# A change to a kernel

A Trainium2 kernel in raw Bass. Each change is traced through the code before it is run; then its result is given, and at the end why.

## The inputs

From the reference program:

~~~python
D_MODEL = 1024
BATCH = 1
SEQ = 256
DEPTH = 1
HEAD_DIM = 64
BLOCK_Q = 128
N_SB_HEADS = 4
DIL_PATTERNS = ((128, 1), (512, 4), (2048, 16))
N_DIL_GROUPS = len(DIL_PATTERNS)
N_DIL_HEADS = 4
N_FOX_HEADS = 4
N_DIFF_HEADS = 4
DIFF_QK_DIM = HEAD_DIM // 2
N_BRANCH = 4
BRANCH_WIDTH = 4 * HEAD_DIM
D_FF = 4 * D_MODEL
RMS_EPS = 1e-6
N_ALIBI = N_DIL_GROUPS * N_DIL_HEADS + N_DIFF_HEADS
SB_W = N_SB_HEADS * HEAD_DIM
DIL_W = N_DIL_GROUPS * N_DIL_HEADS * HEAD_DIM
FOX_W = N_FOX_HEADS * HEAD_DIM
DIFF_QK_W = N_DIFF_HEADS * 2 * DIFF_QK_DIM
DIFF_V_W = N_DIFF_HEADS * HEAD_DIM
GATE_W = N_BRANCH * D_MODEL
SPLIT_SIZES = (SB_W,) * 3 + (DIL_W,) * 3 + (FOX_W,) * 3 + (N_FOX_HEADS,) + (DIFF_QK_W, DIFF_QK_W, DIFF_V_W) + (GATE_W,)
D_IN = sum(SPLIT_SIZES)
SPLIT_OFFSETS = tuple(sum(SPLIT_SIZES[:i + 1]) for i in range(len(SPLIT_SIZES) - 1))
DEPTH_2 = 2
N_A_LAYERS = DEPTH_2 // 2
N_B_LAYERS = DEPTH_2 - N_A_LAYERS
RET_HEADS = 4
RET_CHUNK = 128
NSA_HEADS = 16
def setup_inputs(seed=0):
    out = dict(first_inputs(seed))
    for name, value in second_inputs(seed + 1).items():
        if name != "x":
            out[name + "_2"] = value
    return out
def setup_inputs(seed=0):
    import zlib
    import numpy as np
    out = dict(_drawn_inputs(seed))
    spreads = {}
    factors = {'lambda_q2': 3.128, 'lambda_k2': 2.994}
    for name, (base, spread) in spreads.items():
        noise = np.random.default_rng([zlib.crc32(name.encode()), seed]).standard_normal(out[name].shape)
        drawn = base * np.exp(spread * noise) if base else spread * noise
        out[name] = __import__('jax').numpy.asarray(drawn.astype(out[name].dtype))
    for name, factor in factors.items():
        out[name] = (out[name] * factor).astype(out[name].dtype)
    return out
~~~

## The kernel

This version passes the check below. Parts that the changes do not touch are left out, as marked.

~~~python
from contextlib import ExitStack
import numpy as np
import concourse.bass as bass
from concourse import mybir
F32 = mybir.dt.float32
F32R = mybir.dt.float32r
ALU = mybir.AluOpType
ACT = mybir.ActivationFunctionType
AX_X = mybir.AxisListType.X
P = 128
SEQ = 256
D = 1024
KT = D // P
TT = SEQ // P
HD = 64
CW = 256
# ... lines 17 to 21 left out
N_CMP, CMP_LEN, CMP_STRIDE, CMP_HIDDEN = 15, 32, 16, 256
# ... lines 23 to 31 left out
START = {}
N_CHUNKS = 0
for _name, _n in PHASES:
    START[_name] = N_CHUNKS
# ... lines 36 to 39 left out
GROUP = {}
_g = 0
for _name, _n in PHASES:
    GROUP[_name] = _g
# ... lines 44 to 68 left out
def build(nc, io):
    with ExitStack() as ctx:
        def sb(name, shape, dt=F32, where=None):
            return (where or ctx).enter_context(nc.sbuf_tensor(name, shape, dt))
        def sem(name):
            return ctx.enter_context(nc.semaphore(name))
# ... lines 75 to 78 left out
        hh = sb("hh", [P, KT, SEQ], F32R)
        hl = sb("hl", [P, KT, SEQ], F32R)
        ident = sb("ident", [P, P])
# ... lines 82 to 91 left out
        w2k = sb("w2k", [P, 2, HD])
        w2v = sb("w2v", [P, 2, HD])
# ... lines 94 to 97 left out
        diff_g = sb("diff_g", [P, HD])
        negmax = sb("negmax", [P, 8, 8])
        rowsum = sb("rowsum", [P, 8, 8])
# ... lines 101 to 114 left out
        q_b, k_b = arena_after(upper, ("q_b", [HD, 2, 4, SEQ], F32), ("k_b", [HD, 2, 4, SEQ], F32))
# ... lines 116 to 130 left out
        (ksw, vsw, nbias, cbias, ys2, relb, hot, stripsb, kct, vct, peb, hidc, pe_in, gate_n, o_n, gate_f) = arena(
            ("ksw", [HD, 2, GROUPS, SEQ], F32), ("vsw", [P, 2, TT, CW], F32), ("nbias", [P, 16, SEQ], F32),
            ("cbias", [P, TT, 16, N_CMP], F32), ("ys2", [P, TT, D], F32), ("relb", [33, 16], F32),
            ("hot", [33, 384], F32), ("stripsb", [16, 384], F32), ("kct", [HD, 60], F32),
            ("vct", [N_CMP, GROUPS, HD], F32), ("peb", [P, 2, 2], F32), ("hidc", [P, 2, 2, 60], F32),
            ("pe_in", [P, 2, 16, 2], F32), ("gate_n", [P, TT, 48], F32), ("o_n", [P, TT, CW], F32),
            ("gate_f", [48, SEQ], F32))
        after_nsa = 47 * 1024
        nq, ns, npt = arena_after(after_nsa, ("nq", [HD, 4, 4, SEQ], F32), ("ns", [P, 2, 6 * CW], F32),
                                  ("npt", [P, 3, 512], F32))
# ... lines 141 to 147 left out
        acc = [ctx.enter_context(nc.psum_tensor(f"acc{i}", [P, 512], F32)) for i in range(2)]
        aux = ctx.enter_context(nc.psum_tensor("aux", [P, 6, 512], F32))
# ... lines 150 to 184 left out
        wg_ready, cb_out = sem("wg_ready"), sem("cb_out")
        gath, cmp_raw, cmp_turned, cmp_b, cmp_hid, cmp_kv, kct_out = (sem("gath"), sem("cmp_raw"), sem("cmp_turned"), sem("cmp_b"),
                                                                 sem("cmp_hid"), sem("cmp_kv"), sem("kct_out"))
        ng_mm, ng_out = sem("ng_mm"), sem("ng_out")
        n_scores, n_sout, n_max, n_exp, n_turn, n_pt, n_pv, n_o = (sem("n_scores"), sem("n_sout"), sem("n_max"), sem("n_exp"),
                                                                   sem("n_turn"), sem("n_pt"), sem("n_pv"), sem("n_o"))
        nys_ready, nys_turned, nys_hi, nys_lo = sem("nys_ready"), sem("nys_turned"), sem("nys_hi"), sem("nys_lo")
        y_out = sem("y_out")
        def group_out(engine, g):
            g = g if isinstance(g, At) else At(g)
# ... lines 195 to 202 stand in the diff
            return b // 3, b % 3
        def backwards(ap):
            return ap[:, :, :, ::-1]
        def split_hi(act, c):
            c = c if isinstance(c, At) else At(c)
            if c.it is None and c.const >= N_CHUNKS:
                return
            s = c.mod(SLOTS)
            wait(act, full[s], (c.div(SLOTS) + 1) * 16)
            wait(act, mm_done, c - (SLOTS - 1))
            nc.scalar.activation(wh[:, s, :], raw[:, s, :], ACT.Copy).then_inc(hi_ready, 1)
        def split_lo(dve, c):
            c = c if isinstance(c, At) else At(c)
            if c.it is None and c.const >= N_CHUNKS:
                return
            s = c.mod(SLOTS)
            wait(dve, hi_ready, c + 1)
            nc.vector.tensor_tensor(wl[:, s, :], raw[:, s, :], wh[:, s, :].bitcast(F32),
                                    ALU.subtract).then_inc(lo_ready, 1)
        def take(pe, c):
            wait(pe, lo_ready, c + 1)
        def claim(pe, g):
            wait(pe, acc_out[g.mod(2)], g.div(2))
            return acc[g.mod(2)]
        def mm(*args, start=False, stop=False):
            return nc.tensor.matmul(*args, start=start, stop=stop)
        def product_t(pe, c, g, ah, al, ready=None):
            c, g = (c if isinstance(c, At) else At(c)), (g if isinstance(g, At) else At(g))
            take(pe, c)
            bank, s = claim(pe, g), c.mod(SLOTS)
            for sub in range(2):
                out = bank[:, sub * SEQ:(sub + 1) * SEQ]
                for k in range(KT):
                    if ready and sub == 0:
                        pe.wait_ge(*ready(k))
                    cols = slice(k * CW + sub * P, k * CW + (sub + 1) * P)
                    mm(out, wh[:, s, cols], ah[:, k, :], start=(k == 0))
                    mm(out, wh[:, s, cols], al[:, k, :])
                    last = mm(out, wl[:, s, cols], ah[:, k, :], stop=(k == KT - 1))
            last.then_inc(mm_done, 1)
        def product_n(pe, c, g, ah, al, k0=0, nk=KT, total=KT, ready=None):
# ... lines 244 to 247 left out
            bank, s = acc[g.mod(2)], c.mod(SLOTS)
# ... lines 249 to 269 left out
        def norm_pool(pool, n):
            for t in range(TT):
                pool.wait_ge(squares, TT * n + t + 1)
                nc.gpsimd.tensor_scalar(means[:, t:t + 1], sums[:, t:t + 1], 1.0 / D, EPS, ALU.mult, ALU.add
# ... lines 274 to 278 left out
        def norm_dve_diagonals(dve, n):
            for t in range(TT):
                dve.wait_ge(rstd_ready, TT * n + t + 1)
                nc.vector.tensor_scalar(scale_d[:, t, :], ident[:], rstd[:, t:t + 1], None,
                                        ALU.mult).then_inc(diag_ready, 1)
        def norm_pe(pe, m):
            for t in range(TT):
                pe.wait_ge(diag_ready, TT * m + t + 1)
                for k in range(KT):
                    c0 = (k % 2) * SEQ + t * P
                    tr = mm(aux[:, k // 2, c0:c0 + P], x[:, t, k * P:(k + 1) * P], scale_d[:, t, :], start=True, stop=True)
                    if t == TT - 1 and k % 2:
                        tr.then_inc(turned, 1)
        def norm_act_hi(act, n, count, slot, dst):
            for k in range(KT):
                if k % 2 == 0:
                    act.wait_ge(turned, 4 * n + k // 2 + 1)
                nc.scalar.activation(dst[:, k, :], aux[:, k // 2, (k % 2) * SEQ:(k % 2 + 1) * SEQ], ACT.Copy,
# ... lines 297 to 310 left out
        def _(sp):
            for t in range(TT):
                sp.dma_start(x[:, t, :], io["x"][t * P:(t + 1) * P]).then_inc(x_in[t], 16)
            sp.dma_start(ident[:], io["ident"]).then_inc(const_in, 16)
# ... lines 315 to 333 left out
        def _(pool):
# ... lines 335 to 349 left out
            g.tensor_scalar(small[:, 0, :], small[:, 1, :], 1.0 / HD, EPS, ALU.mult, ALU.add).then_inc(rstd_step, 1)
# ... lines 351 to 353 left out
            for n in range(1, 3):
                for j in range(4):
# ... lines 356 to 359 left out
                    g.tensor_tensor(a, a, b, ALU.add).then_inc(mix_sum, 1)
# ... lines 361 to 376 left out
            for h in range(RET_HEADS):
                for i in range(2):
# ... lines 379 to 384 left out
                    g.tensor_tensor(dst[:, 1, :], ra[:, 1, 0, :], ra[:, 0, 1, :], ALU.add).then_inc(rot_out, 1)
# ... lines 386 to 418 left out
            pool.wait_ge(ng_mm, 1)
# ... lines 420 to 438 left out
        def _(act):
# ... lines 440 to 446 left out
            def forget_act():
                act.wait_ge(dve_step, 2)
                a.activation(lam[:, 2:4], lam[:, 0:2], ACT.Exp).then_inc(act_step, 1)
# ... lines 450 to 452 left out
                a.activation(fz[:, 1], fz[:, 1], ACT.Exp, scale=-1.0).then_inc(f_e, 1)
                act.wait_ge(f_e, 2)
                a.activation(fz[:, 1], fz[:, 1], ACT.Ln, bias=1.0).then_inc(f_e, 1)
# ... lines 456 to 475 left out
            def v_out(p):
# ... lines 477 to 479 left out
                a.activation(v_b[:, p % 2].rearrange("p t n -> p (t n)"), acc[g % 2][:],
                             ACT.Copy).then_inc(acc_out[g % 2], 1)
            def exps(b):
                if b == 0:
# ... lines 484 to 487 left out
                    a.activation(t, t, ACT.Exp, scale=-1.0).then_inc(sb_l, 1)
                    act.wait_ge(sb_l, 2)
                    a.activation(t, t, ACT.Ln, bias=1.0).then_inc(sb_l, 1)
                    return
                act.wait_ge(probs_max, 2 * b)
                for t in range(TT):
                    for h in range(4):
                        w = P * (t + 1)
                        lo = h * P if t == 0 else 512 + h * SEQ
                        ins = a.activation(s_b1[:, lo:lo + w], s_b1[:, lo:lo + w], ACT.Exp,
                                           bias=negmax[:, b, 4 * t + h:4 * t + h + 1],
                                           accum_out=rowsum[:, b, 4 * t + h:4 * t + h + 1])
                ins.then_inc(probs_ready, 1)
            def pt_out(b):
                for j in range(3):
                    act.wait_ge(probs_turned, 3 * b + j + 1)
                    a.activation(pt_b1[:, j, :], aux[:, (3, 4, 0)[j], :], ACT.Copy).then_inc(pt_ready, 1)
            for p in range(6):
# ... lines 506 to 510 left out
                if p == 1:
                    act.wait_ge(sb_e, 1)
                    a.activation(s_b1[:], s_b1[:], ACT.Exp).then_inc(probs_ready, 1)
# ... lines 514 to 520 left out
                if p == 4:
                    act.wait_ge(sb_c, 1)
                    a.activation(small[:, 2:5, :], small[:, 2:5, :], ACT.Exp).then_inc(act_step, 1)
# ... lines 524 to 546 left out
            for k in range(KT):
                if k % 2 == 0:
                    act.wait_ge(ys_turned, k // 2 + 1)
                a.activation(ysh1[:, k, :], aux[:, k // 2, (k % 2) * SEQ:(k % 2 + 1) * SEQ], ACT.Copy).then_inc(ys_hi, 1)
            for i in range(4):
                split_hi(act, START["branch"] + i + 3)
            for j in range(4):
                act.wait_ge(mix_ready, j + 1)
                a.activation(hh[:, 2 * j:2 * j + 2, :], gate[:, 2 * j:2 * j + 2, :], ACT.Copy).then_inc(norm_hi, 1)
            for i in range(4):
                split_hi(act, START["out"] + i + 3)
# ... lines 558 to 560 left out
            def hi_part(n, slot, dst):
                m = n if n < 3 else n - 1
                for k in range(KT):
                    if k % 2 == 0:
                        act.wait_ge(turned, 4 * m + k // 2 + 1)
                    a.activation(dst[:, k, :], aux[:, k // 2, (k % 2) * SEQ:(k % 2 + 1) * SEQ], ACT.Copy,
# ... lines 567 to 570 left out
            norm(1, 4, 1, hh, x_after("out"))
            with act.Fori(0, 4) as it:
                for s in range(4):
# ... lines 574 to 576 left out
                    split_hi(act, c + 3)
                    wait(act, mm_done, c + 1)
                    a.activation(r1[:, s % 2, 0].rearrange("p a n -> p (a n)"), acc[g.mod(2)][:], ACT.Relu
                                 ).then_inc(acc_out[g.mod(2)], 1)
                    wait(act, sq_ready, n + 1)
                    a.activation(hid1h[:, bass.ds((n * 2).value, 2), :], r1[:, s % 2, 1], ACT.Copy).then_inc(hid_hi, 1)
            for i in range(16):
                split_hi(act, START["down"] + i + 3)
            norm_act_squares(act, 2, x_after("down"))
            norm(3, 0, 2, hh, lambda t: [(first_done, t + 1)])
            for h in range(RET_HEADS):
                c0, g0 = START["ret"] + 6 * h, GROUP["ret"] + 6 * h
                for i in range(6):
                    split_hi(act, c0 + i + 3)
                    g = g0 + i
                    if i in (2, 3):
                        act.wait_ge(mm_done, c0 + i + 1)
                        wait(act, ro_done, 2 * h)
                        a.activation(rv[:, :, (i - 2) * CW:(i - 1) * CW],
                                     acc[g % 2][:].rearrange("p (t n) -> p t n", t=2), ACT.Copy).then_inc(acc_out[g % 2], 1)
                    if i in (4, 5):
                        act.wait_ge(mm_done, c0 + i + 1)
                        wait(act, ro_y, 2 * h)
                        a.activation(rg[:, :, (i - 4) * CW:(i - 3) * CW],
                                     acc[g % 2][:].rearrange("p (t n) -> p t n", t=2), ACT.Silu).then_inc(acc_out[g % 2], 1)
# ... lines 602 to 607 left out
                for kk in range(4):
                    if kk % 2 == 0:
                        act.wait_ge(ry_turned, 2 * h + kk // 2 + 1)
                    a.activation(yth[:, 4 * h + kk, :], aux[:, 1 + kk // 2, (kk % 2) * SEQ:(kk % 2 + 1) * SEQ],
                                 ACT.Copy).then_inc(yt_hi, 1)
            def post(n, name, per, junk):
                c0, g0 = START[name], GROUP[name]
                for cb in range(4):
                    for i in range(per):
                        split_hi(act, c0 + per * cb + i + 3)
# ... lines 618 to 620 left out
                    for t in range(TT):
                        a.activation(junk[:, t, 0:CW], acc[g % 2][:, t * CW:(t + 1) * CW], ACT.Square, scale=D ** -0.5,
                                     accum_out=psums[:, t, cb:cb + 1]
                                     ).then_inc(post_sq, 1)
            def ffn_act(layer):
                name = f"ffn_in_{layer}"
                n0 = 16 + FFN_KT * layer
                def one(c, g, n, s, tile, first):
                    split_hi(act, c + 3)
                    wait(act, mm_done, c + 1)
                    a.activation(fsil[:, s % 2, :], acc[g.mod(2)][:, 0:SEQ], ACT.Silu).then_inc(sil_out, 1)
                    group_out(act, g)
                    a.activation(hid2h[:, tile, :], ft[:, s % 2:s % 2 + 1, :], ACT.Copy).then_inc(hid_hi, 1)
# ... lines 634 to 640 left out
            norm(4, 0, 3, hh, lambda t: [(post_done, t + 1)])
# ... lines 642 to 644 left out
            for slot, dst in ((6, kvh), (4, hh)):
                for k in range(KT):
# ... lines 647 to 650 left out
                    a.activation(dst[:, k, :], aux[:, k // 2, (k % 2) * SEQ:(k % 2 + 1) * SEQ], ACT.Copy,
                                 scale=gains[:, slot, k:k + 1]).then_inc(norm_hi, 1)
            for i in range(6):
                split_hi(act, START["kv"] + i + 3)
                if i == 1:
                    act.wait_ge(ng_mm, 1)
                    a.activation(gate_f[:].rearrange("p (t n) -> p t n", t=2),
                                 aux[0:48, 0, 0:SEQ].rearrange("p (t n) -> p t n", t=2)[:, :, ::-1],
                                 ACT.Sigmoid).then_inc(ng_out, 1)
            for i in range(4):
# ... lines 661 to 686 stand in the diff
                for half in range(2):
                    ins = a.activation(nq[:, i].rearrange("p (s h) (t n) -> p s h t n", h=2, t=2)[:, :, half],
                                       backwards(bank[HD * half:HD * half + HD, :]
# ... lines 690 to 702 stand in the diff
                if k % 2 == 0:
                    act.wait_ge(nys_turned, k // 2 + 1)
                a.activation(ysh2[:, k, :].rearrange("p (t n) -> p t n", t=2), turned_back(k), ACT.Copy).then_inc(nys_hi, 1)
            post(2, "nsa_out", 1, o_n)
            norm(6, 0, 5, hh, lambda t: [(post_done, 2 * TT + t + 1)])
            ffn_act(1)
            post(3, "ffn_out_1", 3, ft)
        @block.vector
        def _(dve):
            v = nc.vector
            steps = [0]
            def chain(ins):
                steps[0] += 1
                ins.then_inc(dve_step, 1)
                dve.wait_ge(dve_step, steps[0])
            dve.wait_ge(const_in, 16 * 2)
            norm_dve_diagonals(dve, 0)
            split_lo(dve, 0)
            norm_dve_lo(dve, 0, 0, hl, hh)
            for c in range(1, AHEAD):
                split_lo(dve, c)
            dve.wait_ge(table_in, 16 * 7)
            chain(v.tensor_tensor(lamp[:], lams[:, 0:4:2, :], lams[:, 1:4:2, :], ALU.mult))
            chain(v.tensor_reduce(lam[:, 0:2], lamp[:], AX_X, ALU.add))
# ... lines 727 to 729 left out
            def forget_z():
                dve.wait_ge(f_done, 1)
                v.tensor_scalar(fz[:, 0], aux[0:4, 4, 0:SEQ], b_f[:, 0:1], -1.0, ALU.add, ALU.mult).then_inc(f_in, 1)
            def forget_sums():
                dve.wait_ge(f_e, 3)
                chain(v.scalar_tensor_tensor(fz[:, 0], fz[:, 0], 0.0, fz[:, 1], ALU.max, ALU.add))
                chain(v.tensor_tensor_scan(cum[:, 1], fz[:, 0], fz[:, 0], 0.0, ALU.add, ALU.max))
                v.tensor_scalar(cum[:, 0], cum[:, 1], -1.0, None, ALU.mult).then_inc(cum_out, 1)
                dve.wait_ge(act_step, 1)
                chain(v.tensor_tensor(lam[:, 4:5], lam[:, 2:3], lam[:, 3:4], ALU.subtract))
                chain(v.tensor_scalar(lam[:, 5:6], lam[:, 4:5], LAMBDA_INIT, -1.0, ALU.add, ALU.mult))
            def k_out(p):
# ... lines 742 to 744 left out
                bank = acc[g % 2]
                if p < 5:
                    for half in range(2):
                        ins = v.tensor_copy(k_b[:, p % 2].rearrange("p (s h) n -> p s h n", h=2)[:, :, half, :],
                                            bank[HD * half:HD * half + HD, :].rearrange("p (s n) -> p s n", s=2))
# ... lines 750 to 759 left out
            def softmax_in(b):
# ... lines 761 to 763 left out
                bias = bias_b[:, b % 2]
                chain(v.tensor_tensor(heads(s_b1[:, 0:512]), heads(aux[:, 0, :]), bias[:, :, P:SEQ], ALU.add))
                ins = v.tensor_tensor(s_b1[:, 512:1536].rearrange("p (h n) -> p h n", h=4),
                                      aux[:, 1:3, :].rearrange("p a (h n) -> p (a h) n", h=2), bias, ALU.add)
                ins.then_inc(scores_out, 1)
                dve.wait_ge(scores_out, b + 1)
                if b == 0:
                    t = pt_b1[:].rearrange("p a n -> p (a n)")
                    dve.wait_ge(sb_l, 3)
                    chain(v.scalar_tensor_tensor(t, s_b1[:], 0.0, t, ALU.max, ALU.add))
                    for tt in range(TT):
                        for h in range(4):
                            w = P * (tt + 1)
                            lo = h * P if tt == 0 else 512 + h * SEQ
                            seg = t[:, lo:lo + w][:, ::-1]
                            ins = v.tensor_tensor_scan(seg, seg, seg, 0.0, ALU.add, ALU.max)
                    chain(ins)
                    v.tensor_tensor(s_b1[:], s_b1[:], t, ALU.subtract).then_inc(sb_e, 1)
                    return
                v.tensor_reduce(negmax[:, b, 0:4], heads(s_b1[:, 0:512]), AX_X, ALU.max, negate=True).then_inc(probs_max, 1)
                v.tensor_reduce(negmax[:, b, 4:8], heads(s_b1[:, 512:1536]), AX_X, ALU.max, negate=True).then_inc(probs_max, 1)
            def cols(ap, branch):
                return ap[:, :, branch * CW:(branch + 1) * CW].rearrange("p t (h d) -> p t h d", h=4)
            def per_row(c):
                return c.rearrange("p (t h a) -> p t h a", t=2, a=1).broadcast_to([P, 2, 4, HD])
# ... lines 789 to 792 left out
            def attn_out(b):
# ... lines 794 to 798 left out
                elif b == 4:
                    chain(v.reciprocal(coef[:, 4, :], rowsum[:, 4, :]))
                    v.tensor_tensor(cols(ys1, 2), o_bank(), per_row(coef[:, 4, :]), ALU.mult).then_inc(o_out, 1)
                elif b == 5:
                    chain(v.reciprocal(coef[:, 5, :], rowsum[:, 5, :]))
                    v.tensor_tensor(og_of(0), o_bank(), per_row(coef[:, 5, :]), ALU.mult).then_inc(o_out, 1)
                else:
                    chain(v.reciprocal(coef[:, 6, :], rowsum[:, 6, :]))
                    chain(v.tensor_scalar(coef[:, 7, :], coef[:, 6, :], lam[:, 5:6], None, ALU.mult))
                    v.tensor_tensor(og_of(1), o_bank(), per_row(coef[:, 7, :]), ALU.mult).then_inc(o_out, 1)
            def dilated():
# ... lines 810 to 813 left out
                for i in range(3):
                    ins = v.tensor_tensor(small[:, 2 + i, :], m, negmax[:, 1 + i, :], ALU.subtract)
                ins.then_inc(sb_c, 1)
                dve.wait_ge(act_step, 2)
                for i in range(3):
                    ins = v.tensor_tensor(small[:, 5 + i, :], small[:, 2 + i, :], rowsum[:, 1 + i, :], ALU.mult)
# ... lines 820 to 823 left out
                for i in range(3):
                    ins = v.tensor_tensor(coef[:, i, :], small[:, 2 + i, :], small[:, 6, :], ALU.mult)
                chain(ins)
                for i in range(3):
                    ins = v.tensor_tensor(og_of(i), og_of(i), per_row(coef[:, i, :]), ALU.mult)
# ... lines 829 to 831 left out
            def differential():
# ... lines 833 to 835 left out
                v.tensor_reduce(small[:, 1, :], og_of(0).rearrange("p t h d -> p (t h) d"), AX_X, ALU.add).then_inc(ro_sq, 1)
# ... lines 837 to 872 left out
            for n in range(4):
                split_lo(dve, START["branch"] + n + 3)
                for j in range(4):
# ... lines 876 to 884 left out
                    v.tensor_tensor(gg, gg, acc[g % 2][:], ALU.mult).then_inc(acc_out[g % 2], 1)
                    if n == 3:
# ... lines 887 to 889 left out
                        v.tensor_tensor(aa, aa, gate[:, n * KT + 2 * j:n * KT + 2 * j + 2, :], ALU.add).then_inc(mix_ready, 1)
# ... lines 891 to 962 left out
            def post(n, name, per, mixed, grow):
                c0, g0 = START[name], GROUP[name]
                dve.wait_ge(grow_in[n + 1], 16)
                for cb in range(4):
# ... lines 967 to 970 left out
                    if cb == 3:
                        v.tensor_reduce(psum1[:], psums[:], AX_X, ALU.add).then_inc(post_step, 1)
# ... lines 973 to 979 left out
                for t in range(TT):
                    v.scalar_tensor_tensor(x[:, t, :], mixed[:, t, :], rstd[:, t:t + 1], x[:, t, :], ALU.mult,
                                           ALU.add).then_inc(post_done, 1)
            def ffn_dve(layer):
# ... lines 984 to 986 left out
                def one(c, g, n, m, s):
                    split_lo(dve, c + 3)
                    wait(dve, sil_out, m + 1)
                    wait(dve, hid_lo, n + 1)
                    v.tensor_tensor(ft[:, s % 2, :], fsil[:, s % 2, :], acc[g.mod(2)][:, SEQ:2 * SEQ], ALU.mult
# ... lines 992 to 1001 left out
            lo_part(3, hl, hh, 28)
# ... lines 1003 to 1006 left out
            lo_part(4, hl, hh, 36 + KT)
            kv, g0 = START["kv"], GROUP["kv"]
            def t2_take(i):
# ... lines 1010 to 1013 left out
                bank = acc[g % 2]
                for half in range(2):
                    for sh in range(2):
                        ins = v.tensor_copy(
                            t2[HD * sh:HD * sh + HD].rearrange("p (s h) n -> p s h n", h=2)[:, :, half, 0:SEQ - sh],
                            bank[HD * half:HD * half + HD, :].rearrange("p (s n) -> p s n", s=2)[:, :, sh:SEQ])
# ... lines 1020 to 1022 left out
                for half in range(2):
                    s_ap = src[:, 0:CMP_STRIDE:2, :, half:half + N_CMP]
# ... lines 1025 to 1028 left out
                for half in range(2):
                    s_ap = src[:, 0:CMP_STRIDE:2, :, half:half + N_CMP]
# ... lines 1031 to 1033 left out
            def plain_k(i, dst):
                g = g0 + i
                dve.wait_ge(mm_done, kv + i + 1)
                for half in range(2):
                    ins = v.tensor_copy(dst.rearrange("p (s h) n -> p s h n", h=2)[:, :, half, :],
                                        acc[g % 2][HD * half:HD * half + HD, :].rearrange("p (s n) -> p s n", s=2))
                ins.then_inc(acc_out[g % 2], 1)
            def plain_v(i, dst):
                g = g0 + i
                dve.wait_ge(mm_done, kv + i + 1)
                v.tensor_copy(dst.rearrange("p t n -> p (t n)"), acc[g % 2][:]).then_inc(acc_out[g % 2], 1)
            def cmp_bias(j):
                dve.wait_ge(cmp_turned, j + 1)
                v.tensor_copy(peb[:, j, 0:2], aux[:, 2 + j, 60:125:64]).then_inc(cmp_b, 1)
# ... lines 1048 to 1054 left out
            split_lo(dve, kv + 3)
            t2_take(0)
            split_lo(dve, kv + 4)
            t2_take(1)
            split_lo(dve, kv + 5)
# ... lines 1060 to 1062 left out
            split_lo(dve, kv + 6)
            plain_v(3, vsw[:, 0])
            split_lo(dve, kv + 7)
            plain_k(4, ksw[:, 1])
            split_lo(dve, kv + 8)
            plain_v(5, vsw[:, 1])
            for j in range(2):
                split_lo(dve, START["cmp"] + 2 * j + 3)
                split_lo(dve, START["cmp"] + 2 * j + 4)
                cmp_out(j)
            def n_softmax(b):
                g, kind = n_batch(b)
                dve.wait_ge(n_scores, b + 1)
                if b == 0:
                    dve.wait_ge(nbias_in, 16)
                nm, nsb = negmax[:, b % 4, :], ns[:, b % 2]
                if kind < 2:
                    bias = nbias[:, 4 * g:4 * g + 4, :]
                    chain(v.tensor_tensor(heads(nsb[:, 0:512]), heads(aux[:, 0, :]), bias[:, :, P:SEQ], ALU.add))
                    v.tensor_tensor(nsb[:, 512:1536].rearrange("p (h n) -> p h n", h=4),
                                    aux[:, 1:3, :].rearrange("p a (h n) -> p (a h) n", h=2), bias, ALU.add
                                    ).then_inc(n_sout, 1)
                    dve.wait_ge(n_sout, b + 1)
                    v.tensor_reduce(nm[:, 0:4], heads(nsb[:, 0:512]), AX_X, ALU.max, negate=True)
                    v.tensor_reduce(nm[:, 4:8], heads(nsb[:, 512:1536]), AX_X, ALU.max, negate=True).then_inc(n_max, 1)
                else:
                    if b == 2:
                        dve.wait_ge(cb_out, 1)
                    s = nsb[:, 0:120].rearrange("p (t h n) -> p t h n", t=2, h=4)
# ... lines 1092 to 1116 stand in the diff
                gg = gate_n[:, :, 12 * g:12 * g + 12].rearrange("p t (h b) -> p t h b", b=3)[:, :, :, which]
                chain(v.tensor_tensor(cc.rearrange("p (t h) -> p t h", t=2),
                                      small[:, 1, :].rearrange("p (t h) -> p t h", t=2), gg, ALU.mult))
                dst = cols(ys2, g)
                if kind == 0:
                    v.tensor_tensor(dst, o_bank(), per_row(cc), ALU.mult).then_inc(n_o, 1)
                else:
                    tmp = o_n[:].rearrange("p t (h d) -> p t h d", h=4)
                    v.tensor_tensor(tmp, o_bank(), per_row(cc), ALU.mult).then_inc(n_o, 1)
                    dve.wait_ge(n_o, b + 1)
                    ins = v.tensor_tensor(dst, dst, tmp, ALU.add)
                    if b == 11:
# ... lines 1129 to 1136 stand in the diff
            for k in range(KT):
                if k % 2 == 0:
                    dve.wait_ge(nys_hi, k + 2)
                v.tensor_tensor(ysl2[:, k, :].rearrange("p (t n) -> p t n", t=2), turned_back(k),
                                ysh2[:, k, :].bitcast(F32).rearrange("p (t n) -> p t n", t=2), ALU.subtract).then_inc(nys_lo, 1)
            post(2, "nsa_out", 1, mixed1, growb)
            norm_dve_diagonals(dve, 6)
            lo_part(5, hl, hh, 52)
            ffn_dve(1)
            post(3, "ffn_out_1", 3, mixed2, grow2)
        @block.tensor
        def _(pe):
# ... lines 1149 to 1152 left out
            def few_rows(h, l, n, bank):
                out = aux[0:n, bank, 0:SEQ]
                for k in range(KT):
                    mm(out, h[:, k, :], hh[:, k, :], start=(k == 0))
                    mm(out, h[:, k, :], hl[:, k, :])
                    last = mm(out, l[:, k, :], hh[:, k, :], stop=(k == KT - 1))
                return last
            def scores(b):
                p = min(b, 5)
                group_out(pe, GROUP["qkv"] + 3 * p)
                group_out(pe, GROUP["qkv"] + 3 * p + 1)
# ... lines 1164 to 1166 left out
                n = 32 if b > 4 else HD
# ... lines 1168 to 1181 left out
            def turn_probs(s, ready, count, turned_sem):
                wait(pe, ready, count)
                for j in range(3):
                    for h in range(4):
                        src = s[:, h * P:(h + 1) * P] if j == 0 else s[:, 512 + h * SEQ + (j - 1) * P:512 + h * SEQ + j * P]
                        tr = nc.tensor.transpose(aux[:, (3, 4, 0)[j], h * P:(h + 1) * P], src, ident[:])
                    tr.then_inc(turned_sem, 1)
            def turn(b):
                turn_probs(s_b1, probs_ready, b + 1, probs_turned)
            def pv(b):
                p = min(b, 5)
                group_out(pe, GROUP["qkv"] + 3 * p + 2)
                wait(pe, o_out, b)
                for h in range(4):
                    vh = lambda kt: v_b[:, p % 2, kt, h * HD:(h + 1) * HD]
                    if h == 0:
                        pe.wait_ge(pt_ready, 3 * b + 3)
                    mm(aux[:, 5, h * HD:(h + 1) * HD], pt_b1[:, 0, h * P:(h + 1) * P], vh(0), start=True, stop=True)
                    out = aux[:, 5, 256 + h * HD:256 + (h + 1) * HD]
# ... lines 1201 to 1203 left out
            for p in range(6):
                product_t(pe, 3 * p, GROUP["qkv"] + 3 * p, hh, hl, None if p else normed(0))
# ... lines 1206 to 1208 left out
                product_t(pe, 3 * p + 1, GROUP["qkv"] + 3 * p + 1, hh, hl)
                if p > 1:
                    turn(p - 1)
                product_n(pe, 3 * p + 2, GROUP["qkv"] + 3 * p + 2, hh, hl)
# ... lines 1213 to 1218 left out
            product_t(pe, c, g, hh, hl)
            turn(5)
            product_t(pe, c + 1, g + 1, hh, hl)
            pv(5)
            scores(6)
            product_t(pe, c + 2, g + 2, hh, hl)
            turn(6)
            product_t(pe, c + 3, g + 3, hh, hl)
            pv(6)
            with pe.Fori(0, 3) as it:
                for s in range(4):
                    product_t(pe, At(c + 4 + s, 4, it), At(g + 4 + s, 4, it), hh, hl)
            def turn_ys(ys, sem_, ready):
                pe.wait_ge(ready, 1)
                for k in range(KT):
                    for t in range(TT):
                        c0 = (k % 2) * SEQ + t * P
                        tr = nc.tensor.transpose(aux[:, k // 2, c0:c0 + P], ys[:, t, k * P:(k + 1) * P], ident[:])
                    if k % 2:
                        tr.then_inc(sem_, 1)
# ... lines 1239 to 1259 left out
            for i in range(4):
                product_n(pe, START["out"] + i, GROUP["out"] + i, hh, hl,
                          ready=None if i else lambda k: (norm_lo, KT + k // 2 + 1))
            norm_pe(pe, 1)
            with pe.Fori(0, 4) as it:
                for s in range(4):
                    product_t(pe, At(START["up"] + s, 4, it), At(GROUP["up"] + s, 4, it), hh, hl,
# ... lines 1267 to 1274 left out
            for h in range(RET_HEADS):
                c0, g0 = START["ret"] + 6 * h, GROUP["ret"] + 6 * h
                product_t(pe, c0, g0, hh, hl, None if h else normed(20))
                product_t(pe, c0 + 1, g0 + 1, hh, hl)
                product_n(pe, c0 + 2, g0 + 2, hh, hl)
# ... lines 1280 to 1286 left out
                product_n(pe, c0 + 3, g0 + 3, hh, hl)
                pe.wait_ge(st_out, h + 1)
                group_out(pe, g0 + 2)
                group_out(pe, g0 + 3)
# ... lines 1291 to 1294 left out
                product_n(pe, c0 + 4, g0 + 4, hh, hl)
                product_n(pe, c0 + 5, g0 + 5, hh, hl)
                pe.wait_ge(ro_y, 2 * h + 2)
                wait(pe, yt_lo, 4 * h)
                for kk in range(4):
                    for t in range(TT):
                        cc = (kk % 2) * SEQ + t * P
                        tr = nc.tensor.transpose(aux[:, 1 + kk // 2, cc:cc + P], ry[:, t, kk * P:(kk + 1) * P], ident[:])
                    if kk % 2:
                        tr.then_inc(ry_turned, 1)
# ... lines 1305 to 1308 left out
            def ffn_pe(layer, before):
                i0, g0 = START[f"ffn_in_{layer}"], GROUP[f"ffn_in_{layer}"]
                with pe.Fori(0, 5) as it:
                    for s in range(4):
                        product_t(pe, At(i0 + s, 4, it), At(g0 + s, 4, it), hh, hl, None if s else normed(before))
                for s in range(20, 22):
                    product_t(pe, i0 + s, g0 + s, hh, hl)
# ... lines 1316 to 1324 left out
            product_t(pe, kv, g0, kvh, kvl, normed(36))
# ... lines 1326 to 1328 left out
            few_rows(wgh, wgl, 48, 0).then_inc(ng_mm, 1)
            mm(aux[0:16, 4, 0:384], relb[:], hot[:], start=True, stop=True).then_inc(strip_mm, 1)
            product_t(pe, kv + 1, g0 + 1, kvh, kvl)
            product_t(pe, kv + 2, g0 + 2, kvh, kvl)
            product_n(pe, kv + 3, g0 + 3, kvh, kvl)
            product_t(pe, kv + 4, g0 + 4, kvh, kvl)
# ... lines 1335 to 1350 left out
            def turn_cmp(j):
                pe.wait_ge(cmp_raw, j + 1)
                for sub in range(2):
                    tr = nc.tensor.transpose(aux[:, 2 + j, 64 * sub:64 * sub + 62], cmp_s[:, j, P * sub:P * (sub + 1)],
                                             ident[0:62, 0:62])
                tr.then_inc(cmp_turned, 1)
            turn_cmp(0)
            product_t(pe, START["nsa_q"], GROUP["nsa_q"], hh, hl)
            turn_cmp(1)
            product_t(pe, START["nsa_q"] + 1, GROUP["nsa_q"] + 1, hh, hl)
            pe.wait_ge(cmp_hid, 4)
            pe.wait_ge(strip_out, 1)
            for sub in range(2):
                mm(aux[0:HD, 4, 0:60], w2k[:, sub, :], hidc[:, 0, sub, :], start=(sub == 0), stop=(sub == 1))
            for g in range(GROUPS):
                for sub in range(2):
# ... lines 1367 to 1380 stand in the diff
                        if kind == 2:
                            out, rhs = aux[:, 0, (t * 4 + h) * N_CMP:(t * 4 + h + 1) * N_CMP], kct[:, g * N_CMP:(g + 1) * N_CMP]
                        else:
                            out = (aux[:, 0, h * P:(h + 1) * P] if t == 0 else
                                   aux[:, 1 + h // 2, (h % 2) * SEQ:(h % 2 + 1) * SEQ])
                            rhs = ksw[:, kind, g, 0:P * (t + 1)]
                        last = mm(out, nq[:, g, h, toks], rhs, start=True, stop=True)
                last.then_inc(n_scores, 1)
# ... lines 1389 to 1402 stand in the diff
                pe.wait_ge(n_pt, n_turns_before(b + 1))
                wait(pe, n_o, b)
                for h in range(4):
                    o0, o1 = aux[:, 5, h * HD:(h + 1) * HD], aux[:, 5, 256 + h * HD:256 + (h + 1) * HD]
                    if kind == 2:
                        mm(o0, npt[0:N_CMP, 0, h * P:(h + 1) * P], vct[:, g, :], start=True, stop=True)
                        last = mm(o1, npt[0:N_CMP, 1, h * P:(h + 1) * P], vct[:, g, :], start=True, stop=True)
                    else:
                        vv = lambda kt: vsw[:, kind, kt, g * HD:(g + 1) * HD]
                        mm(o0, npt[:, 0, h * P:(h + 1) * P], vv(0), start=True, stop=True)
# ... lines 1413 to 1425 stand in the diff
                n_pv_of(b)
            turn_ys(ys2, nys_turned, nys_ready)
            for i in range(4):
                product_n(pe, START["nsa_out"] + i, GROUP["nsa_out"] + i, ysh2, ysl2,
                          ready=None if i else lambda k: (nys_lo, k + 1))
            norm_pe(pe, 5)
            ffn_pe(1, 52)
def alibi(n=16):
    return 2.0 ** (-8.0 * np.arange(1, n + 1) / n)
def t5_bucket(dist):
# ... lines 1436 to 1439 left out
def shape_constants():
# ... lines 1441 to 1446 left out
    bias = [tiles(dist > 0, zero)]
    for (window, dil), first in zip(((128, 1), (512, 4), (2048, 16)), (0, 8, 12)):
        bias.append(tiles((dist >= 0) & (dist <= window) & (dist % dil == 0), slopes[first:first + 4]))
    bias.append(tiles(dist >= 0, zero))
    bias += [tiles(dist >= 0, slopes[4:8])] * 2
# ... lines 1452 to 1463 left out
    return {
        "ident": np.eye(P, dtype=f), "bias1": np.stack(bias).astype(f),
# ... lines 1466 to 1475 left out
def lay_out(a):
# ... lines 1477 to 1521 left out
    return {
# ... lines 1523 to 1529 left out
        "w2k": a["cmp_w2_k_2"].reshape(2, P, HD).transpose(1, 0, 2),
# ... lines 1531 to 1551 left out
~~~

## The check

Each version is built for the chip and then run in the instruction-level simulator with its race detector on. The run must end, and the outputs must be finite and agree with the reference within bounds. A version can fail by a data race, a semaphore race, a deadlock, NaN or inf, wrong values, a read of memory that it has not written, or a refusal by the build. The simulator fills memory that was never written with NaN and refuses most reads of bytes that still belong to an earlier tile. The race detector takes semaphore waits and drains, with what follows from them, as order. Queue order serves between TensorE's matmuls and transposes, except in the row-tile case below; on another engine it does not order a compute instruction's write after an earlier compute instruction's read, whatever the distance. It also counts as data races, when nothing orders them, two engines on one PSUM bank and 32-partition quadrant, reads included; two matmuls from different row tiles of one tiling mode into one bank and quadrant; and two Pool instructions in which different Q7 cores both read or both write the same 16 partitions, the cores being counted from each operand's start partition. A wait on an engine's compute instruction covers its earlier compute instructions. Most reads of SBUF or PSUM bytes last written under another tensor's name are refused, padding included.

## Change 1, to the kernel above

~~~diff
--- before.py
+++ after.py
@@ -195,8 +195,10 @@
             wait(engine, acc_out[g.mod(2)], g.div(2) + 1)
         def turned_back(k):
             return aux[:, k // 2, (k % 2) * SEQ:(k % 2 + 1) * SEQ].rearrange("p (t n) -> p t n", t=2)[:, :, ::-1]
-        def n_turn_bank(j):
-            return acc[0][:, :] if j == 2 else aux[:, 3 + j, :]
+        def n_turn_bank(b, j):
+            return aux[:, 3 + j, :] if j < 2 else aux[:, 0, :] if b < 2 else acc[0][:, :]
+        def n_turn_order(b):
+            return (0, 1) if b % 3 == 2 else (2, 0, 1)
         def n_turns_before(b):
             return 8 * (b // 3) + 3 * (b % 3)
         def n_batch(b):
@@ -661,26 +663,23 @@
                 split_hi(act, START["cmp"] + i + 3)
             def n_exps(b):
                 act.wait_ge(n_max, b + 1)
+                if b % 3 == 2:
+                    a.activation(ns[:, b % 2, 0:8 * N_CMP], ns[:, b % 2, 0:8 * N_CMP], ACT.Exp).then_inc(n_exp, 1)
+                    return
                 for t in range(TT):
                     for h in range(4):
-                        if b % 3 == 2:
-                            lo, w = (t * 4 + h) * N_CMP, N_CMP
-                        else:
-                            w = P * (t + 1)
-                            lo = h * P if t == 0 else 512 + h * SEQ
+                        w = P * (t + 1)
+                        lo = h * P if t == 0 else 512 + h * SEQ
                         ins = a.activation(ns[:, b % 2, lo:lo + w], ns[:, b % 2, lo:lo + w], ACT.Exp,
                                            bias=negmax[:, b % 4, 4 * t + h:4 * t + h + 1],
                                            accum_out=rowsum[:, b % 4, 4 * t + h:4 * t + h + 1])
                 ins.then_inc(n_exp, 1)
-            for i in range(4):
-                split_hi(act, START["nsa_q"] + i + 3)
-                if i == 3:
-                    n_exps(0)
-                if i < 2:
-                    act.wait_ge(cmp_b, i + 1)
-                    for sub in range(2):
-                        a.activation(hidc[:, i, sub, :], aux[:, 2 + i, 64 * sub:64 * sub + 60], ACT.Silu,
-                                     bias=peb[:, i, sub:sub + 1]).then_inc(cmp_hid, 1)
+            def n_pt_out(b):
+                for i, j in enumerate(n_turn_order(b)):
+                    act.wait_ge(n_turn, n_turns_before(b) + i + 1)
+                    rows = N_CMP if b % 3 == 2 else P
+                    a.activation(npt[0:rows, j, :], n_turn_bank(b, j)[0:rows], ACT.Copy).then_inc(n_pt, 1)
+            def nq_out(i):
                 g = GROUP["nsa_q"] + i
                 act.wait_ge(mm_done, START["nsa_q"] + i + 1)
                 bank = acc[g % 2]
@@ -690,13 +689,27 @@
                                                  .rearrange("p (s t n) -> p s t n", s=2, t=2)),
                                        ACT.Copy, scale=HD ** -0.5)
                 ins.then_inc(acc_out[g % 2], 1)
-            for b in range(12):
-                for j in range(3 if b % 3 < 2 else 2):
-                    act.wait_ge(n_turn, n_turns_before(b) + j + 1)
-                    if b % 3 == 2:
-                        a.activation(npt[0:N_CMP, j, :], aux[0:N_CMP, 3 + j, :], ACT.Copy).then_inc(n_pt, 1)
-                    else:
-                        a.activation(npt[:, j, :], n_turn_bank(j), ACT.Copy).then_inc(n_pt, 1)
+            def hidden(i):
+                act.wait_ge(cmp_b, i + 1)
+                for sub in range(2):
+                    a.activation(hidc[:, i, sub, :], aux[:, 2 + i, 64 * sub:64 * sub + 60], ACT.Silu,
+                                 bias=peb[:, i, sub:sub + 1]).then_inc(cmp_hid, 1)
+            q = START["nsa_q"]
+            split_hi(act, q + 3)
+            hidden(0)
+            nq_out(0)
+            split_hi(act, q + 4)
+            hidden(1)
+            nq_out(1)
+            split_hi(act, q + 5)
+            n_exps(0)
+            nq_out(2)
+            n_pt_out(0)
+            split_hi(act, q + 6)
+            n_exps(1)
+            nq_out(3)
+            for b in range(1, 12):
+                n_pt_out(b)
                 if b + 1 < 12:
                     n_exps(b + 1)
             for k in range(KT):
@@ -1092,25 +1105,18 @@
                     v.tensor_tensor(s, aux[:, 0, 0:120].rearrange("p (t h n) -> p t h n", t=2, h=4),
                                     cbias[:, :, 4 * g:4 * g + 4, :], ALU.add).then_inc(n_sout, 1)
                     dve.wait_ge(n_sout, b + 1)
-                    chain(v.tensor_reduce(nm, nsb[:, 0:120].rearrange("p (t n) -> p t n", n=N_CMP), AX_X, ALU.max,
-                                          negate=True))
-                    v.tensor_scalar(nm, nm, 1e20, None, ALU.min).then_inc(n_max, 1)
-            for i in range(4):
-                if i == 3:
-                    dve.wait_ge(ng_mm, 2)
-                    chain(v.tensor_copy(gate_n[:].rearrange("p t n -> p (t n)"), aux[:, 4, 0:96]))
-                    n_softmax(0)
-                split_lo(dve, START["nsa_q"] + i + 3)
-                if i < 2:
-                    cmp_bias(i)
-                if i == 2:
-                    dve.wait_ge(cmp_kv, 1)
-                    v.tensor_copy(kct[:], aux[0:HD, 4, 0:60])
-                    v.tensor_copy(vct[:], aux[0:N_CMP, 5, 0:256].rearrange("p (g d) -> p g d", g=4)).then_inc(kct_out, 1)
+                    rows = nsb[:, 0:120].rearrange("p (t n) -> p t n", n=N_CMP)
+                    chain(v.tensor_reduce(nm, rows, AX_X, ALU.max, negate=True))
+                    chain(v.tensor_scalar(nm, nm, 1e20, None, ALU.min))
+                    v.tensor_tensor(rows, rows, nm.rearrange("p (t a) -> p t a", a=1).broadcast_to([P, 8, N_CMP]),
+                                    ALU.add).then_inc(n_max, 1)
             def n_out(b):
                 g, kind = n_batch(b)
                 dve.wait_ge(n_pv, b + 1)
                 cc = coef[:, b % 2, :]
+                if kind == 2:
+                    chain(v.tensor_reduce(rowsum[:, b % 4, :], ns[:, b % 2, 0:120].rearrange("p (t n) -> p t n", n=N_CMP),
+                                          AX_X, ALU.add))
                 which = (1, 2, 0)[kind]
                 chain(v.tensor_scalar(small[:, 0, :], rowsum[:, b % 4, :], 1.1754944e-38, None, ALU.max))
                 chain(v.reciprocal(small[:, 1, :], small[:, 0, :]))
@@ -1129,8 +1135,25 @@
                         ins.then_inc(nys_ready, 1)
                     else:
                         chain(ins)
+            q = START["nsa_q"]
+            split_lo(dve, q + 3)
+            cmp_bias(0)
+            split_lo(dve, q + 4)
+            cmp_bias(1)
+            split_lo(dve, q + 5)
+            dve.wait_ge(cmp_kv, 1)
+            v.tensor_copy(kct[:], aux[0:HD, 4, 0:60])
+            v.tensor_copy(vct[:], aux[0:N_CMP, 5, 0:256].rearrange("p (g d) -> p g d", g=4)).then_inc(kct_out, 1)
+            dve.wait_ge(ng_mm, 2)
+            chain(v.tensor_copy(gate_n[:].rearrange("p t n -> p (t n)"), aux[:, 3, 0:96]))
+            n_softmax(0)
+            split_lo(dve, q + 6)
             n_softmax(1)
-            for b in range(12):
+            n_out(0)
+            n_softmax(2)
+            n_out(1)
+            n_softmax(3)
+            for b in range(2, 12):
                 if b + 2 < 12:
                     n_softmax(b + 2)
                 n_out(b)
@@ -1367,14 +1390,14 @@
                     last = mm(aux[0:N_CMP, 5, g * HD:(g + 1) * HD], hidc[:, 1, sub, g * N_CMP:(g + 1) * N_CMP],
                               w2v[:, sub, :], start=(sub == 0), stop=(sub == 1))
             last.then_inc(cmp_kv, 1)
-            product_t(pe, START["nsa_q"] + 2, GROUP["nsa_q"] + 2, hh, hl)
-            pe.wait_ge(kct_out, 1)
             for t in range(TT):
-                tr = nc.tensor.transpose(aux[:, 4, t * 48:(t + 1) * 48], gate_f[:, t * P:(t + 1) * P], ident[0:48, 0:48])
+                tr = nc.tensor.transpose(aux[:, 3, t * 48:(t + 1) * 48], gate_f[:, t * P:(t + 1) * P], ident[0:48, 0:48])
             tr.then_inc(ng_mm, 1)
             def n_scores_of(b):
                 g, kind = n_batch(b)
                 wait(pe, n_sout, b)
+                if 0 < b <= 2:
+                    pe.wait_ge(n_pt, n_turns_before(b - 1) + 1)
                 for h in range(4):
                     for t in range(TT):
                         toks = slice(t * P, (t + 1) * P)
@@ -1389,14 +1412,14 @@
             def n_turn_of(b):
                 pe.wait_ge(n_exp, b + 1)
                 s = ns[:, b % 2]
-                for j in range(3 if b % 3 < 2 else 2):
+                for j in n_turn_order(b):
                     for h in range(4):
                         if b % 3 == 2:
                             lo = (j * 4 + h) * N_CMP
                             tr = nc.tensor.transpose(aux[0:N_CMP, 3 + j, h * P:(h + 1) * P], s[:, lo:lo + N_CMP], ident[:])
                         else:
                             lo = h * P if j == 0 else 512 + h * SEQ + (j - 1) * P
-                            tr = nc.tensor.transpose(n_turn_bank(j)[:, h * P:(h + 1) * P], s[:, lo:lo + P], ident[:])
+                            tr = nc.tensor.transpose(n_turn_bank(b, j)[:, h * P:(h + 1) * P], s[:, lo:lo + P], ident[:])
                     tr.then_inc(n_turn, 1)
             def n_pv_of(b):
                 g, kind = n_batch(b)
@@ -1413,13 +1436,22 @@
                         mm(o1, npt[:, 1, h * P:(h + 1) * P], vv(0), start=True)
                         last = mm(o1, npt[:, 2, h * P:(h + 1) * P], vv(1), stop=True)
                 last.then_inc(n_pv, 1)
-            for i in range(3):
-                group_out(pe, GROUP["nsa_q"] + i)
+            q, gq = START["nsa_q"], GROUP["nsa_q"]
+            group_out(pe, gq)
             n_scores_of(0)
-            product_t(pe, START["nsa_q"] + 3, GROUP["nsa_q"] + 3, hh, hl)
+            product_t(pe, q + 2, gq + 2, hh, hl)
+            n_turn_of(0)
+            group_out(pe, gq + 1)
             n_scores_of(1)
-            group_out(pe, GROUP["nsa_q"] + 3)
-            for b in range(12):
+            product_t(pe, q + 3, gq + 3, hh, hl)
+            n_pv_of(0)
+            n_turn_of(1)
+            n_scores_of(2)
+            n_pv_of(1)
+            group_out(pe, gq + 2)
+            group_out(pe, gq + 3)
+            n_scores_of(3)
+            for b in range(2, 12):
                 n_turn_of(b)
                 if b + 2 < 12:
                     n_scores_of(b + 2)
~~~

### Trace

1. The hunks, in order.
- `n_turn_bank(b, j)`: for j == 2 the bank is aux 0 when b < 2, else `acc[0]`. `n_turn_order`: (2, 0, 1) or, for b % 3 == 2, (0, 1).
- ACT: `n_exps` for kind 2 becomes one Exp over `ns[:, b % 2, 0:120]`, with no bias and no `accum_out`. `n_pt_out`, `nq_out` and `hidden` are split out, and batches 0 and 1 are interleaved with the last query chunks.
- DVE `n_softmax`, kind 2: adds the negated max to the scores in place before `n_max`.
- DVE `n_out`, kind 2: a new reduce of `ns[:, b % 2, 0:120]` into `rowsum[:, b % 4, :]`.
- DVE sequence: rewritten; gate_n is read from aux bank 3 instead of 4.
- PE: the `kct_out` wait is gone, gate transposes go to bank 3, `n_scores_of` waits on `n_pt` for b = 1 and 2, and the batches are reordered.

2. Gate transposes to bank 3. Does anything still read that bank? `turn_cmp(1)` wrote bank 3 (2 + j, j = 1). DVE `cmp_bias(1)` read it before `cmp_b` 2, and ACT `hidden(1)` read it before `cmp_hid` 4. PE does `pe.wait_ge(cmp_hid, 4)` before the w2k matmuls, so both reads are finished. `gate_f` was written by ACT before its `hidden` calls, so the same wait covers it. The transposes raise `ng_mm` to 2, the value DVE waits for.

3. The removed `kct_out` wait. kct is first read by `n_scores_of(2)`, which does `wait(pe, n_sout, b)` with b = 2. On DVE the kct and vct copies precede `n_softmax(0)`, so `n_sout` 2 covers them. vct is first read by `n_pv_of(2)`, later still. For `n_scores_of(0)`, ksw is covered through `cmp_hid` 4, which follows DVE's `cmp_b` 2, which follows the `plain_k` and `plain_v` calls printed before it. nq group 0 has `group_out(pe, gq)`.

4. Bank 0 for batches 0 to 2.
- `n_turn_of(0)` waits `n_exp` 1, which follows `n_max` 1, hence DVE's reads of banks 0 to 2; the gate_n and kct reads of banks 3 and 4 also came earlier on DVE.
- The first transpose group (j = 2) fills aux 0. `n_scores_of(1)` waits `n_pt` >= 0 + 1 = 1, which is ACT's copy of exactly that group.
- `n_turn_of(1)` waits `n_exp` 2, after softmax 1 read bank 0; banks 3 and 4 are free by `n_pt` 3, waited for in `n_pv_of(0)`.
- `n_scores_of(2)` waits `n_pt` >= 3 + 1 = 4, the bank 0 copy of batch 1. `n_scores_of(3)` waits `n_sout` 3, after softmax 2 read bank 0. The bank moves hold.

5. Could the new interleaving deadlock? ACT at `n_exps(0)` needs `n_max` 1; DVE reaches softmax 0 after `cmp_kv` 1, `ng_mm` 2 and `n_scores` 1. PE reaches those after `cmp_hid` 4 and `nq_out(0)`, both ahead of `n_exps(0)` on ACT. `nq_out(2)` needs `mm_done` q + 3, which PE supplies before `n_turn_of(0)`. DVE `split_lo(q + 6)` needs ACT `split_hi(q + 6)`, which comes after `n_pt_out(0)`; PE supplies `n_turn` 3 without needing softmax 1. `n_pv_of(1)` needs `n_o` 1; DVE `n_out(0)` needs only `n_pv` 1. `n_scores_of(3)` needs softmax 2, preceded by `n_out(0)`. No cycle shows.

6. npt reuse. `n_pt_out(1)` overwrites npt that `n_pv_of(0)` reads. Its wait is `n_turn` 4, from `n_turn_of(1)`, issued on PE after `n_pv_of(0)`; the Trainium skill says matmuls start and complete in program order, so this wait covers the reads.

7. The kind 2 operands. `nm` viewed as [128, 8, 1] and broadcast to [128, 8, 15] matches `rows`; all are SBUF fp32 on VectorE. A fully masked row has its bias clamped at 1e20, so the sum stays very negative and Exp gives 0. The single Exp covers 8 * 15 = 120 columns. Legal.

8. The new reduce. `n_out(b)` with kind 2 reads `ns[:, b % 2, 0:120]`. ns is declared `[P, 2, 6 * CW]`, two slots. Do the exponentials of batch 2 still stand there? The DVE loop is `for b in range(2, 12): if b + 2 < 12: n_softmax(b + 2)` and then `n_out(b)`. First trip, b = 2: `n_softmax(4)` runs before `n_out(2)`. 4 % 2 = 0 = 2 % 2, one slot. Kind of 4 is 1, so it writes `nsb[:, 0:512]` and 512:1536, covering columns 0:120. The earlier version took the denominator from `accum_out` in `rowsum[:, b % 4, :]`, four slots deep, so an early softmax did no harm.

9. Is the overwrite of slot 0 itself ordered? `n_softmax(4)` waits `n_scores` 5; on PE `n_scores_of(4)` follows `n_turn_of(2)`, so the transposes have read slot 0. That protects PE's reading only. The later DVE reduce sees batch 4's biased scores instead of batch 2's exponentials.

10. Who else touches slot 0 then? ACT's b = 3 trip runs `n_pt_out(3)` and then `n_exps(4)`, whose first activation (t = 0, h = 0) rewrites `ns[:, 0, 0:128]`. What precedes it: `n_max` 5, raised inside `n_softmax(4)` before `n_out(2)`; and `n_turn` 9 to 11 from `n_turn_of(3)`, which waits `n_exp` 4. On PE `n_turn_of(3)` follows `n_pv_of(2)`, whose `n_pv` 3 starts the DVE reduce. Neither wait carries the reduce's completion: its `dve_step` is waited for by DVE itself, and `n_o` 3, outside DVE, is first needed by `n_pv_of(3)`, after `n_turn_of(3)`.

11. The other direction: could the reduce be ordered after ACT's write? `n_out(2)` waits `n_pv` 3 only, and `n_pv_of(2)` depends on `n_pt` 8, ACT work before `n_exps(4)`. `n_scores_of(4)`, ahead of `n_pv_of(2)` on PE, waits only `n_sout` 4, from softmax 3. So the DVE read and the ACT write of `ns[:, 0, 0:120]` are unordered both ways.

12. Other trips. b = 5 meets `n_softmax(7)` in slot 1 and b = 8 meets `n_softmax(10)` in slot 0, the same pattern. b = 11 has no later softmax and reads the right data. Bank 5 reuse is held by `wait(pe, n_o, b)`; `acc[0]` at b = 3 follows `group_out(pe, gq + 2)` and gq + 3.

13. Ranking. Step 10 is an unordered read and write between DVE and ACT, independent of timing as far as waits go, and is met while running, at batch 2's `n_out`. The wrong denominator of steps 8 and 9 is certain too, but would appear only when outputs are compared. The forecast is a data race on ns slot 0, with wrong values behind it.

Verdict before the run: it fails with a data race (chance of passing: 3 in 100).

### Result

The version produced NaN or inf.

~~~text
NonfiniteError: o_n has 69 nonfinite elements, 0.10528564453125%
~~~

## Trying a fix

Steps 8 and 9 found it; the 69 nonfinite of 65,536 `o_n` elements fit negative sums clamped to 1.1754944e-38, whose reciprocals overflow the product with `o_bank()`. The reduce must precede `n_softmax(b + 2)` and wait for `n_exp` b + 1; this also orders step 10's ACT write.

~~~diff
--- before.py
+++ after.py
@@ -1115,7 +1115,4 @@
                 dve.wait_ge(n_pv, b + 1)
                 cc = coef[:, b % 2, :]
-                if kind == 2:
-                    chain(v.tensor_reduce(rowsum[:, b % 4, :], ns[:, b % 2, 0:120].rearrange("p (t n) -> p t n", n=N_CMP),
-                                          AX_X, ALU.add))
                 which = (1, 2, 0)[kind]
                 chain(v.tensor_scalar(small[:, 0, :], rowsum[:, b % 4, :], 1.1754944e-38, None, ALU.max))
@@ -1155,4 +1152,8 @@
             n_softmax(3)
             for b in range(2, 12):
+                if b % 3 == 2:
+                    dve.wait_ge(n_exp, b + 1)
+                    chain(v.tensor_reduce(rowsum[:, b % 4, :], ns[:, b % 2, 0:120].rearrange("p (t n) -> p t n", n=N_CMP),
+                                          AX_X, ALU.add))
                 if b + 2 < 12:
                     n_softmax(b + 2)
~~~

The chained reduce reads batch b's exponentials before DVE refills the slot, and ACT's next write there needs the later `n_max`. Batches 2, 5, 8 and 11 are all covered. The new wait could deadlock, but `n_exps(b)` needs only `n_softmax(b)`, already done, and turns of batch b - 1, which do not need `n_softmax(b + 2)`. A race in the reordered code that the nonfinite stop hid remains the main risk. Chance of passing: 88 in 100.

The patched version passed the check.

The run confirms that the wait and the chained reduce build, end and agree with the reference; it was not run on a chip. The patch cures the fault and keeps the single Exp. The wait adds no order before `n_softmax(b + 2)` that was not there, since `n_scores_of(b + 2)` already follows `n_turn_of(b)`, which waits for the same `n_exp` count; only the reduce now stands before the softmax. The forecast's "needs only" omits `nq_out(3)` before `n_exps(2)`, which is harmless.

## Why change 1 failed

The deciding rule is in the code: `ns[:, b % 2]` has two slots, and whatever still needs batch b's exponentials must read them before `n_softmax(b + 2)`. Before the change `accum_out` had already put the sum into `rowsum`, four slots deep. The clamp was safe there: a fully masked row has sum 0 and output 0. A chip would be harmed too: the overwrite is ordered ahead of the late reduce, so the denominator is wrong even where finite.

The trace in hindsight. Steps 8 and 9 reached the cause, but step 13 ranked it wrongly: the denominator "would appear only when outputs are compared". The value was never carried through `1.1754944e-38, None, ALU.max`, `v.reciprocal` and `v.tensor_tensor(tmp, o_bank(), per_row(cc), ALU.mult)`. Clamped and inverted, a negative sum gives about 8.5e37, and the product overflows fp32 once |o| times gate exceeds about 4, during the run.

The unordered pair of steps 10 and 11, DVE's reduce and `n_exps(4)` on ACT, still follows from the printed waits, but no run reported it. The patched version does not have it: the chained reduce completes before `n_softmax(4)` raises `n_max` to 5, for which `n_exps(4)` waits.

To carry over. When a sum fused into an earlier instruction becomes a separate later reduce, check that every later write to the buffer it reads, by any engine, is ordered after that reduce. Then carry the stale value through any clamp and reciprocal to see whether it overflows.
